# A change to a kernel

A Trainium2 kernel in raw Bass. Each change is traced through the code before it is run; then its result is given, and at the end why.

## The inputs

From the reference program:

~~~python
D_MODEL = 1024
BATCH = 1
SEQ = 512
DEPTH = 2
MEM_LEN = 256
SB_HEADS = 8
SB_HEAD_DIM = 64
SB_WIDTH = SB_HEADS * SB_HEAD_DIM
SB_BLOCK = 128
GDN_HEADS = 4
GDN_HEAD_DIM = 128
GDN_WIDTH = GDN_HEADS * GDN_HEAD_DIM
GDN_CHUNK = 64
CONV_WIDTH = 4
MIX_WIDTH = SB_WIDTH + GDN_WIDTH
OFF_SB = 3 * SB_WIDTH
OFF_GQKV = OFF_SB + 3 * GDN_WIDTH
OFF_GZ = OFF_GQKV + GDN_WIDTH
OFF_GA = OFF_GZ + GDN_HEADS
N_IN = OFF_GA + GDN_HEADS
XATTN_HEADS = 4
XATTN_HEAD_DIM = D_MODEL // XATTN_HEADS
D_FF = 2816
RMS_EPS = 1e-6
L2_EPS = 1e-6
F32 = jnp.float32
HEAD_DIM = 64
D_MIX = D_MODEL
N_HEADS_FOX = D_MIX // (2 * HEAD_DIM)
N_HEADS_DIL = D_MIX // (2 * HEAD_DIM)
D_FOX = N_HEADS_FOX * HEAD_DIM
D_DIL = N_HEADS_DIL * HEAD_DIM
N_IN_2 = 4 * D_FOX + N_HEADS_FOX + 4 * D_DIL
PLE_DIM = 256
ROPE_THETA = 500000.0
ROPE_DIM = HEAD_DIM // 4
DILATED_PATTERNS = ((128, 1), (512, 4), (2048, 16))
BLOCK = 128
EPS = 1e-6
NEG = -1e30
FORGET_BIAS_INIT = 3.0
_drawn_inputs = setup_inputs
def setup_inputs(seed=0):
    out = dict(first_inputs(seed))
    for name, value in second_inputs(seed + 1).items():
        if name != "x":
            out[name + "_2"] = value
    return out
def setup_inputs(seed=0):
    import zlib
    import numpy as np
    out = dict(_drawn_inputs(seed))
    spreads = {}
    factors = {'ffn1_norm': 4.939,
     'sb_out_norm': 4.295,
     'gdn_out_norm': 6.884,
     'xattn_norm': 8.0,
     'mem_norm': 8.0,
     'ffn2_norm': 7.545,
     'final_norm': 3.119,
     'norm_g_2': 3.229,
     'b_f_2': 47.808,
     'qk_norm_g_2': 5.925,
     'ple_norm_g_2': 12.395}
    for name, (base, spread) in spreads.items():
        noise = np.random.default_rng([zlib.crc32(name.encode()), seed]).standard_normal(out[name].shape)
        drawn = base * np.exp(spread * noise) if base else spread * noise
        out[name] = jnp.asarray(drawn.astype(out[name].dtype))
    for name, factor in factors.items():
        out[name] = (out[name] * factor).astype(out[name].dtype)
    return out
~~~

## The kernel

This version passes the check below. Parts that the changes do not touch are left out, as marked.

~~~python
import numpy as np
import concourse.bass as bass
from concourse import mybir
F32 = mybir.dt.float32
F32R = mybir.dt.float32r
I32 = mybir.dt.int32
ALU = mybir.AluOpType
ACT = mybir.ActivationFunctionType
AX = mybir.AxisListType
P = 128
D = 1024
S = 512
# ... lines 13 to 16 left out
F = 2816
# ... lines 18 to 22 left out
SB_HEADS, SB_DIM = 8, 64
GD_HEADS, GD_DIM = 4, 128
XA_HEADS, XA_DIM = 4, 256
HEADS2, DIM2 = 8, 64
ROPE_DIM, ROPE_THETA = 16, 500000.0
LEVELS = 7
HALF = P // 2
# ... lines 30 to 40 left out
    at, off = {}, 0
    for name, n in parts:
        at[name] = (off, n)
# ... lines 44 to 54 left out
def constants():
    c = np.zeros((P, N_CON), np.float32)
    def put(name, a):
        at, n = CON[name]
        c[:, at:at + n] = a
    r = np.arange(P)
    row, col = r[:, None], r[None, :]
# ... lines 62 to 70 left out
        at = CON["levels"][0] + n * HALF
        c[:, at:at + HALF] = (i // (2 * b) == j // (2 * b)) & (i // b % 2 == 1) & (j // b % 2 == 0)
    at = CON["levels"][0] + (LEVELS - 1) * HALF
    c[:, at:at + HALF] = i == j
    half = ROPE_DIM // 2
# ... lines 76 to 92 left out
        at = CON["dilated"][0] + (TB - 1 - n) * P
# ... lines 94 to 97 left out
class Signal:
    def __init__(self, k, name, count):
        self.sem, self.base = k.semaphore(name), k.claim(name, count)
    def at(self, n):
        return self.sem, self.base + n
# ... lines 103 to 123 left out
class Kernel:
    RAWS, HIGHS, BANKS = 3, 2, 4
    PARTS = (4, 2)
    def __init__(self, nc, slabs):
# ... lines 128 to 131 left out
        keep = self.keep
# ... lines 133 to 155 left out
        self.ps = nc.alloc_psum_tensor("banks", [P, 8, S], F32)
# ... lines 157 to 161 left out
        self.bank_free = nc.alloc_semaphore("bank_free")
# ... lines 163 to 198 left out
    def at(self, name, shape, offset, dt=F32):
        return self.nc.alloc_sbuf_tensor_at(name, shape, dt, offset=offset)
    def scratch(self, name, shape, offset, dt=F32):
        return self.at(name, shape, self.region + offset, dt)
    def keep(self, name, shape, dt=F32):
        t = self.at(name, shape, self.top, dt)
        self.top += -(-int(np.prod(shape[1:])) * 4 // 32) * 32
        return t
    def claim(self, what, n=1):
        at = self.counts.get(what, 0)
# ... lines 209 to 211 left out
        at, size = CON[name]
# ... lines 213 to 237 left out
    def load(self, sp, g):
        if g < len(self.order):
# ... lines 240 to 242 left out
            to, of = self.raw[:, g % self.RAWS, 0:w], self.slabs[at][:, 0:w]
            if half:
                to = to.rearrange("p (s w) -> p s w", s=2)
                of = self.slabs[at:at + 2, :, half[0] * w // 2:(half[0] + 1) * w // 2].rearrange("s p w -> p s w")
# ... lines 247 to 255 left out
    def low(self, dve, g):
        if g < len(self.order):
            w = self.order[g][1]
            dve.wait_ge(self.hi_ready, g + 1)
            self.nc.vector.tensor_tensor(self.wl[:, g % self.RAWS, 0:w], self.raw[:, g % self.RAWS, 0:w],
                                         self.wh[:, g % self.HIGHS, 0:w].bitcast(F32), ALU.subtract) \
                .then_inc(self.split_done, 1)
# ... lines 263 to 266 left out
        ins = self.nc.vector.tensor_tensor(self.wl[:, g % self.RAWS, t], self.raw[:, g % self.RAWS, t],
                                           self.wh[:, g % self.HIGHS, t].bitcast(F32), ALU.subtract)
        if half:
            ins.then_inc(self.split_done, 1)
    def weights(self, g):
        return lambda at, n=P: (self.wh[:, g % self.HIGHS, at:at + n], self.wl[:, g % self.RAWS, at:at + n])
# ... lines 273 to 312 left out
class NextX:
# ... lines 314 to 335 left out
    def low(self, dve, c):
        k = self.k
        dve.wait_ge(k.xh_ready, self.x0 + c + 1)
        k.nc.vector.scalar_tensor_tensor(out=self.x[1][:, c, :], in0=k.h[:, c, :], scalar=self.gain[:, c:c + 1],
                                         in1=self.x[0][:, c, :].bitcast(F32), op0=ALU.mult, op1=ALU.subtract) \
            .then_inc(k.x_ready, 1)
# ... lines 342 to 361 left out
        mm = nc.tensor.matmul(k.ps[:, 7, :], k.ones[:], k.sumsq[:], start=True, stop=True)
# ... lines 363 to 476 left out
    def __init__(self, slabs, at, width, moving, evac, kind="pair", extra=None, before=None):
        self.slabs, self.at, self.width, self.moving, self.evac = slabs, at, width, moving, evac
        self.kind, self.extra, self.before = kind, extra, before
class Job:
    def __init__(self, n, sem, value):
        self.n, self.bank, self.sem, self.value = n, n % Kernel.BANKS, sem, value
class Project(Stage):
# ... lines 484 to 490 left out
        self.jobs = []
# ... lines 492 to 506 left out
        for jobs in self.jobs[s:]:
# ... lines 508 to 572 left out
    def pair(self, pe, r, s, fresh, early):
        k, w = self.k, self.k.weights(self.g0 + s)
        xh, xl, cols = r.moving
# ... lines 576 to 595 left out
    def tokens(self, pe, r, s):
        k, w = self.k, self.k.weights(self.g0 + s)
        xh, xl, cols = r.moving
        blocks = cols // P
        for tb in range(blocks):
# ... lines 601 to 608 left out
    def wide(self, pe, r, s, i):
        k = self.k
        xh, xl, cols = r.moving
        jobs, second = self.jobs[s + 1 - i % 2], i % 2
        for tb, job in enumerate(jobs):
# ... lines 614 to 627 left out
        job, half = self.jobs[s + 1 - i % 2][0], FC // 2
# ... lines 629 to 636 left out
    def gate(self, pe, r, s, fresh, i):
# ... lines 638 to 640 left out
        jobs = self.jobs[s]
# ... lines 642 to 645 left out
        def gate(out):
# ... lines 647 to 668 left out
class CopyOut(Evacuation):
    def __init__(self, dest, rows, cols=S, scale=None, then=None):
        self.dest, self.rows, self.cols, self.scale, self.then = dest, rows, cols, scale, then
# ... lines 672 to 676 left out
    def vector(self, k, dve, jobs, n, i):
        to, of = self.dest[:, 2 * i + n, 0:self.cols], k.ps[:, jobs[n].bank, 0:self.cols]
# ... lines 679 to 684 left out
class TokensOut(Evacuation):
    def __init__(self, dest, columns):
        self.dest, self.columns = dest, columns
    def vector(self, k, dve, jobs, n, i):
        of = k.ps[:, jobs[n].bank, :].rearrange("p (t c) -> p t c", c=2 * P)
        to = self.dest[:, 2 * n:2 * n + 2, i * 2 * P:(i + 1) * 2 * P]
        r = self.columns[:, 2 * n:2 * n + 2].unsqueeze(2).broadcast_to([P, 2, 2 * P])
        ins = k.nc.vector.tensor_tensor(to, of, r, ALU.mult)
# ... lines 693 to 697 left out
        to = self.dest[:, n, i // 2 * S:(i // 2 + 1) * S]
# ... lines 699 to 721 left out
        to = (self.silu, self.hid)[n][:, i % 2, :]
# ... lines 723 to 744 left out
        self.next_x, self.gate, self.product = next_x, gate, product
# ... lines 746 to 792 left out
class LoadX(Stage):
# ... lines 794 to 797 left out
    def sync(self, sp):
        k, (xT, fin, con, par1, par2) = self.k, self.sources
        rows = xT.rearrange("(c p) s -> c p s", p=P)
# ... lines 801 to 861 left out
class Store(Stage):
    def __init__(self, k, out, gated):
        self.k, self.out, self.jobs, self.last = k, out, [jobs[1] for jobs in gated.jobs], gated.jobs[-1]
    def sync(self, sp):
        k, rows = self.k, self.out.rearrange("(c p) s -> c p s", p=P)
# ... lines 867 to 869 left out
        for half in range(2):
# ... lines 871 to 875 left out
    at, n = PAR1[name]
    return k.par1[:, l, at:at + n]
def par2(k, l, name):
    at, n = PAR2[name]
    return k.par2[:, l, at:at + n]
class HeadNorm(Side):
    PAIRS, BUFFERS = 4, 3
    def __init__(self, k, jobs, sq, tables, at):
        self.k, self.jobs, self.sq, self.tables = k, jobs, sq, tables
# ... lines 885 to 910 left out
    def low(self, p):
        return self.sq_lo[p % self.BUFFERS][:]
# ... lines 913 to 915 left out
        nc, ps = self.k.nc, self.k.ps
# ... lines 917 to 938 left out
        nc, ps = self.k.nc, self.k.ps
# ... lines 940 to 972 left out
        nc, ps = self.k.nc, self.k.ps
# ... lines 974 to 991 left out
class TokenProducts(Side):
# ... lines 993 to 995 left out
        self.both = k.scratch("token_w", [P, KC, P], offset, F32R)
        self.rows = k.scratch("token_rows", [P, S], offset + 8192)
# ... lines 998 to 1002 left out
        self.rows_ready = Signal(k, "tokenproducts_rows_ready", 1)
        self.turned_ready = Signal(k, "tokenproducts_turned_ready", 1)
        self.copied = Signal(k, "tokenproducts_copied", 1)
    def gpsimd(self, pool):
        pool.wait_ge(self.k.slab_used, self.of.g0)
        self.k.nc.gpsimd.memset(self.both[:].bitcast(F32), 0.0).then_inc(self.zeroed.sem, 1)
    def scalar(self, act, s):
        if s == 0:
            act.wait_ge(*self.zeroed.at(1))
            self.k.nc.scalar.activation(self.both[:, :, 0:8], self.w, ACT.Copy).then_inc(self.hi_ready.sem, 1)
    def vector(self, dve, s):
# ... lines 1014 to 1018 left out
        elif s == 2:
            dve.wait_ge(*self.ready.at(1))
            nc.vector.tensor_tensor(self.rows[:], self.k.ps[:, 6, :], self.k.rstd[:], ALU.mult) \
              .then_inc(self.rows_ready.sem, 1)
# ... lines 1023 to 1025 left out
    def tensor(self, pe, s):
# ... lines 1027 to 1035 left out
        elif s == 4:
            pe.wait_ge(*self.rows_ready.at(1))
# ... lines 1038 to 1041 left out
class ForgetGates(Side):
# ... lines 1043 to 1050 left out
        self.rows_ready = Signal(k, "forgetgates_rows_ready", 1)
# ... lines 1052 to 1059 left out
    def vector(self, dve, s):
# ... lines 1061 to 1070 left out
        elif s == 6:
# ... lines 1072 to 1075 left out
            nc.vector.tensor_copy(copies, a.unsqueeze(2).broadcast_to([P, TB, 3, H])).then_inc(self.soft_ready.sem, 1)
        elif s == 7:
            chain = Chain(dve, self.chained, 4)
            sums = k.ps[:, 6, :]
            dve.wait_ge(*self.rows_ready.at(1))
            to = self.key_sum[:, P:P + S]
            chain(nc.vector.tensor_copy(to, sums))
            for at in (32, 96):
                low = slice(at, at + 32)
                chain(nc.vector.tensor_tensor(to[low], sums[low], to[low].bitcast(F32), ALU.subtract))
            nc.vector.tensor_copy(self.key_sum[:, 0:P], self.key_sum[:, P:2 * P])
    def tensor(self, pe, s):
        if s == 7:
# ... lines 1089 to 1093 left out
            mm.then_inc(self.rows_ready.sem, 1)
class SplitInput(Side):
    def __init__(self, k, src, hi, lo, buf, after):
        self.k, self.src, self.hi, self.lo, self.buf, self.after = k, src, hi, lo, buf, after
# ... lines 1098 to 1102 left out
    def scalar(self, act, s):
        if s == 1:
            act.wait_ge(*self.landed.at(16))
            self.k.nc.scalar.activation(self.hi[:], self.buf[:], ACT.Copy).then_inc(self.hi_ready.sem, 1)
# ... lines 1107 to 1114 left out
UNITS = TB * GD_HEADS
# ... lines 1116 to 1139 left out
class Mixer(Stage):
    PAIRS = SB_HEADS // 2
    BATCH = ((), (0,), (1, 2, 3, 4, 5), (6, 7, 8, 9, 10))
    def __init__(self, k, l, x, qk, v, raw, z, ab, tokens, memT, gain, kt):
        self.k, self.l, self.x, self.qk, self.v, self.raw, self.z, self.tokens = k, l, x, qk, v, raw, z, tokens
        self.memT, self.mem_gain = memT, gain
        at = hbm(STREAM1, l * SLABS1, "gdn")
# ... lines 1147 to 1184 left out
        H, pairs = SB_HEADS, self.PAIRS
        self.z_ready, self.clamped, self.exp_done = signal("sb_z", pairs), signal("sb_clamped", H), signal("sb_exp", H)
# ... lines 1187 to 1200 left out
        self.kb_ready, self.turned, self.kept = signal("gd_kb", TB), signal("gd_turned", TB), signal("gd_kept", TB)
# ... lines 1202 to 1219 left out
    def of(self, a, c):
# ... lines 1221 to 1239 left out
    def gpsimd(self, pool):
# ... lines 1241 to 1271 left out
        for g in range(2):
            for r in range(2):
                rows, units = self.rows(r), self.group(g)
# ... lines 1275 to 1289 left out
    def rows(self, r):
        return slice(HALF * r, HALF * r + HALF)
# ... lines 1292 to 1302 left out
    def tensor(self, pe):
        k, nc, ps = self.k, self.k.nc, self.k.ps
# ... lines 1305 to 1331 left out
        def values(p):
# ... lines 1333 to 1338 left out
            for b in range(TB):
                n = S - b * P
                for c in range(2):
                    at = KEY_AT[c][b]
                    mm = nc.tensor.matmul(ps[64 * c:64 * c + 64, 2, b * P:S],
                                          v[:, b, (2 * p + c) * SB_DIM:(2 * p + c + 1) * SB_DIM],
                                          self.prob[:, at:at + n], start=b == 0, stop=b == TB - 1,
                                          skip_group_check=True)
# ... lines 1347 to 1368 left out
        for b in (2, 3):
            pe.wait_ge(k.bank_free, self.banks_ready[b])
# ... lines 1371 to 1375 left out
        pe.wait_ge(k.bank_free, self.banks_ready[0])
        v_block(2)
        v_block(3).then_inc(k.slab_used, 1)
        for p in range(self.PAIRS):
            slab_ready(2 * p)
            if p == 0:
                pe.wait_ge(k.bank_free, self.banks_ready[1])
                slab(0, 8, 16)
                pe.wait_ge(k.bank_free, self.v_ready[1])
# ... lines 1385 to 1417 left out
    def tensor_rows(self, pe, c):
# ... lines 1419 to 1432 left out
        if c >= 2:
            pe.wait_ge(*self.kept.at(c - 1))
# ... lines 1435 to 1450 left out
            nc.tensor.transpose(self.bank(grow)[:, h, :], self.heads(4, c)[:, h, :], k.c("ident"))
        pe.wait_ge(*self.kb_ready.at(c + 1))
        for h in range(GD_HEADS):
            mm = nc.tensor.transpose(self.bank(brow)[:, h, :], self.heads(8, c)[:, h, :], k.c("ident"))
# ... lines 1455 to 1461 left out
    def tensor_product(self, pe, n, g):
        nc = self.k.nc
        if n == 0:
            pe.wait_ge(*(self.kept, self.vb_kept)[g].at(3))
# ... lines 1466 to 1469 left out
        units = range(8 * g, 8 * g + 8)
        for u in units:
            for r in range(2):
                rows = self.rows(r)
# ... lines 1474 to 1476 left out
    def tensor_change(self, pe, n, g):
# ... lines 1478 to 1481 left out
        for u in range(8 * g, 8 * g + 8):
            for r in range(2):
                rows = self.rows(r)
                mm = nc.tensor.matmul(self.change_bank(g)[rows, u - 8 * g, :], self.m1[rows, u, :],
                                      self.odd(self.dh[rows, u:u + 1, :], n), start=True, stop=True,
                                      skip_group_check=True)
# ... lines 1488 to 1572 left out
    def scalar(self, act):
        k, nc, g = self.k, self.k.nc, self.gates
        soft, raw, sc = self.soft, self.raw, self.scores()
        def exps(p):
            for c in range(2):
                act.wait_ge(*self.clamped.at(2 * p + c + 1))
                nc.scalar.activation(self.head(soft, c), self.head(soft, c), ACT.Exp).then_inc(self.exp_done.sem, 1)
        def logs(p):
            for c in range(2):
                act.wait_ge(*self.exp_done.at(2 * p + c + 1))
# ... lines 1583 to 1608 left out
        for to, of in ((self.tail, "neg_tail"), (self.full, "neg_ones")):
            nc.scalar.activation(to[:], k.c(of), ACT.Copy).then_inc(self.signs.sem, 1)
# ... lines 1611 to 1613 left out
        for p in range(self.PAIRS):
# ... lines 1615 to 1631 left out
            if p == 0:
                act.wait_ge(*g.sums.at(1))
                act.wait_ge(*g.kend_sum.at(1))
                nc.scalar.activation(g.bg[:], k.ps[:, 2, 0:UNITS], ACT.Exp).then_inc(g.exps.sem, 1)
                nc.scalar.activation(g.egl[:], k.ps[:, 2, UNITS:2 * UNITS], ACT.Exp).then_inc(g.exps.sem, 1)
# ... lines 1637 to 1680 left out
        for c in range(TB):
            act.wait_ge(*self.w_ready.at(c + 1))
            nc.scalar.activation(self.of(self.kbg, c), self.bank(c), ACT.Copy).then_inc(self.w_copied.sem, 1)
# ... lines 1684 to 1688 left out
    def scalar_rows(self, act, c):
# ... lines 1690 to 1692 left out
        nc.scalar.activation(self.of(self.egrow, c), self.bank(grow), ACT.Exp).then_inc(self.egrow_done.sem, 1)
    def scalar_decay(self, act, c):
        nc = self.k.nc
        act.wait_ge(*self.diff_done.at(c + 1))
        nc.scalar.activation(self.of(self.dec, c), self.of(self.dec, c), ACT.Exp).then_inc(self.dec_exp.sem, 1)
    def scalar_keep(self, act, c, part):
# ... lines 1699 to 1702 left out
        to, col = (self.kend, g.kend) if part else (self.kbg, g.bg)
# ... lines 1704 to 1706 left out
        if part:
            ins.then_inc(self.kept.sem, 1)
# ... lines 1709 to 1716 left out
    def vector(self, dve):
        k, nc, g = self.k, self.k.nc, self.gates
        soft, raw, ps, sc = self.soft, self.raw, self.k.ps, self.scores()
# ... lines 1720 to 1742 left out
        def v_out(n):
# ... lines 1744 to 1747 left out
            of = ps[:, 2 - 2 * n, :].rearrange("p (t c) -> p t c", c=2 * P)
            r = k.rcol[:, 2 * n:2 * n + 2].unsqueeze(2).broadcast_to([P, 2, 2 * P])
            nc.vector.tensor_tensor(self.v[:, 2 * n:2 * n + 2, 2 * P:4 * P], of, r, ALU.mult).then_inc(k.bank_free, 1)
# ... lines 1751 to 1792 left out
        for p in range(self.PAIRS):
# ... lines 1794 to 1811 left out
            if p == 0:
                dve.wait_ge(*g.sums.at(1))
                nc.vector.tensor_copy(g.gsum[:], ps[:, 2, 0:UNITS]).then_inc(g.gc_kept.sem, 1)
# ... lines 1815 to 1872 left out
        ins = self.k.nc.vector.scalar_tensor_tensor(out=self.mem_lo[:, c, :], in0=self.mem[:, c, :],
                                                    scalar=self.mem_gain[:, c:c + 1],
                                                    in1=self.mem_hi[:, c, :].bitcast(F32),
                                                    op0=ALU.mult, op1=ALU.subtract)
# ... lines 1877 to 1898 left out
    def vector_lower(self, dve, c):
        nc, kk = self.k.nc, self.base(c)[2]
        lt, dec, low = self.of(self.lt, c), self.of(self.dec, c), slice(HALF, P)
# ... lines 1902 to 1917 left out
    def vector_unit(self, dve, c):
        ident, dh = self.mask(LEVELS - 1).unsqueeze(1).broadcast_to([P, GD_HEADS, HALF]), self.of(self.dh, c)
        dve.wait_ge(*self.dt_chain.at(c + 1))
        self.k.nc.vector.tensor_tensor(dh, ident, dh, ALU.subtract).then_inc(self.dt_ready.sem, 1)
    def vector_turn(self, dve, c):
        dve.wait_ge(*self.dt_ready.at(c + 1))
        self.k.nc.vector.transpose(self.of(self.d, c), self.of(self.dh, c)).then_inc(self.d_ready.sem, 1)
# ... lines 1925 to 1945 left out
    def vector_scan(self, dve):
        nc, H, g = self.k.nc, GD_HEADS, self.gates
        for c in range(TB):
            dve.wait_ge(*self.u_ready.at(c + 1))
            nc.vector.tensor_copy(self.of(self.vb, c), self.bank(4 + c)).then_inc(self.u_copied.sem, 1)
            self.memory_low(dve, KC // 2 + c)
        for c in range(TB):
            dve.wait_ge(*self.u_copied.at(c + 1))
            if c == 0:
                nc.vector.tensor_copy(self.vn[:, 0, :, :], self.of(self.vb, 0)).then_inc(self.vn_ready.sem, 1)
# ... lines 1956 to 1981 left out
class GdnNorm(Side):
# ... lines 1983 to 1992 left out
    def scalar(self, act, s):
# ... lines 1994 to 2016 left out
        elif s == 5:
            for c in range(4):
                act.wait_ge(*self.gated.at(c + 1))
                nc.scalar.activation(self.x[0][:, 4 + c, :], self.y[:, c, :], ACT.Copy).then_inc(self.hi_ready.sem, 1)
        elif s == 4:
            act.wait_ge(*self.mixer.normed.at(12))
            for c in range(4):
                nc.scalar.activation(self.x[0][:, c, :], self.mixer.o[:, c, :], ACT.Copy).then_inc(self.mixer.hi_ready.sem, 1)
# ... lines 2025 to 2067 left out
class MemoryStats(Side):
# ... lines 2069 to 2078 left out
    def scalar(self, act, s):
# ... lines 2080 to 2083 left out
        elif s == 4:
            act.wait_ge(*self.total.at(1))
            for n, (to, of) in enumerate(((k.mrow, k.ps[:, 6, 0:M]), (k.mcol, k.ps[:, 6, M:M + M // P]))):
                nc.scalar.activation(to[:], of, ACT.Ln, scale=1.0 / D, bias=EPS).then_inc(self.logged.sem, 1)
# ... lines 2088 to 2106 left out
class CrossAttend(Stage):
    TURNED = 6
    def __init__(self, k, slabs, x, queries, to, at, q, kt, v):
        self.k, self.x, self.queries, self.to, self.q, self.kt, self.v = k, x, queries, to, q, kt, v
# ... lines 2111 to 2113 left out
        self.jobs = [[Job(k.claim("job"), k.half_done, k.claim("half") + 1),
                      Job(k.claim("job"), k.slab_used, self.g0 + s + 1)] for s in range(2)]
        (a, b), (c, d) = ([job.bank for job in jobs] for jobs in self.jobs)
        self.units, B = XA_HEADS * TB, TB
# ... lines 2118 to 2121 left out
        self.mx, self.nm, self.sm, self.ri = (
            k.scratch(n, [P, B], at + 12288 + 32 * i)
            for i, n in enumerate(("row_max", "minus_row_max", "row_sum", "row_scale")))
        self.z_ready, self.max_ready, self.neg_ready = (Signal(k, f"attend_{n}", 16) for n in ("z", "max", "neg"))
        self.exp_done, self.inv_ready, self.p_ready = (Signal(k, f"attend_{n}", 16) for n in ("exp", "inv", "p"))
# ... lines 2127 to 2129 left out
        self.y_ready, self.hi_ready, self.lo_ready = (Signal(k, f"attend_{n}", 8) for n in ("y", "hi", "lo"))
# ... lines 2131 to 2136 left out
    def weights(self, u):
        return self.prob[:, u % TB, :]
    def col(self, a, u):
        return a[:, u % TB:u % TB + 1]
# ... lines 2141 to 2143 left out
    def tensor(self, pe):
        k, nc, ps = self.k, self.k.nc, self.k.ps
        xh, xl, _ = self.x
        def scores(h):
            pe.wait_ge(k.bank_free, self.queries_of(h))
            for u in range(TB * h, TB * h + TB):
                if u >= TB:
                    pe.wait_ge(*self.exp_done.at(u - 3))
                if h == 1 and u % TB == 2:
                    pe.wait_ge(k.bank_free, self.queries_of(2))
# ... lines 2154 to 2158 left out
        def slab(s):
            pe.wait_ge(k.split_done, self.g0 + s + 1)
            w = k.weights(self.g0 + s)
            for c, job in enumerate(self.jobs[s]):
                pe.wait_ge(k.bank_free, job.n - k.BANKS + 1)
# ... lines 2164 to 2167 left out
        def turn(h):
            if h == 0:
                pe.wait_ge(*self.exp_done.at(TB))
# ... lines 2171 to 2180 left out
        def out(h):
            pe.wait_ge(*self.pt_first.at(h + 1))
            pe.wait_ge(*self.pt_rest.at(h + 1))
            if h == 0:
                pe.wait_ge(k.bank_free, self.queries_of(3))
            elif h == 1:
                pe.wait_ge(*self.y_ready.at(2))
            elif h == 2:
                pe.wait_ge(*self.exp_done.at(self.units))
            else:
                pe.wait_ge(*self.y_ready.at(4))
# ... lines 2192 to 2211 left out
        pe.wait_ge(*self.y_ready.at(6))
    def scalar(self, act):
        k, nc, ps = self.k, self.k.nc, self.k.ps
        def exp(u):
# ... lines 2216 to 2218 left out
            nc.scalar.activation(self.weights(u), self.scores_of(u), ACT.Exp, bias=self.col(self.nm, u),
                                 accum_out=self.col(self.sm, u)).then_inc(self.exp_done.sem, 1)
        def scale(u):
            act.wait_ge(*self.inv_ready.at(u + 1))
            nc.scalar.activation(self.weights(u), self.weights(u), ACT.Copy, scale=self.col(self.ri, u)) \
# ... lines 2224 to 2230 left out
        def copy_first(h):
# ... lines 2232 to 2234 left out
            nc.scalar.activation(self.pt[:, h % 2, 0, :], ps[:, self.TURNED, :], ACT.Copy) \
              .then_inc(self.pt_first.sem, 1)
        def high(h):
            for c in (2 * h, 2 * h + 1):
                act.wait_ge(*self.y_ready.at(c + 1))
                nc.scalar.activation(self.to[0][:, c, :], k.sq[:, c % 2, :], ACT.Copy).then_inc(self.hi_ready.sem, 1)
# ... lines 2241 to 2254 left out
    def vector(self, dve):
        k, nc, ps = self.k, self.k.nc, self.k.ps
        def top(u):
            dve.wait_ge(*self.z_ready.at(u + 1))
            nc.vector.tensor_reduce(self.col(self.mx, u), self.scores_of(u), AX.X, ALU.max) \
              .then_inc(self.max_ready.sem, 1)
            dve.wait_ge(*self.max_ready.at(u + 1))
            if u >= TB:
                dve.wait_ge(*self.exp_done.at(u - 3))
            nc.vector.tensor_scalar(self.col(self.nm, u), self.col(self.mx, u), -1.0, None, ALU.mult) \
              .then_inc(self.neg_ready.sem, 1)
        def invert(u):
            dve.wait_ge(*self.exp_done.at(u + 1))
            if u >= TB:
                dve.wait_ge(*self.p_ready.at(u - 3))
            nc.vector.reciprocal(self.col(self.ri, u), self.col(self.sm, u)).then_inc(self.inv_ready.sem, 1)
        def soften(h):
            top(TB * h)
            for u in range(TB * h, TB * h + TB):
                if u % TB < TB - 1:
                    top(u + 1)
                invert(u)
        def queries(s):
            for n, job in enumerate(self.jobs[s]):
# ... lines 2279 to 2285 left out
        def take(h):
            dve.wait_ge(*self.o_ready.at(h + 1))
            for c in (2 * h, 2 * h + 1):
                if c >= 2:
                    dve.wait_ge(*self.lo_ready.at(c - 1))
                nc.vector.tensor_copy(k.sq[:, c % 2, :], ps[:, self.out_banks[h][c % 2], :]) \
                  .then_inc(self.y_ready.sem, 1)
        def low(h):
            for c in (2 * h, 2 * h + 1):
                dve.wait_ge(*self.hi_ready.at(c + 1))
                nc.vector.tensor_tensor(self.to[1][:, c, :], k.sq[:, c % 2, :], self.to[0][:, c, :].bitcast(F32),
                                        ALU.subtract).then_inc(self.lo_ready.sem, 1)
# ... lines 2298 to 2301 left out
        k.low(dve, self.g0 + 2)
# ... lines 2303 to 2308 left out
        low(0)
        take(1)
        copy_rest(3)
        low(1)
        take(2)
        low(2)
        k.low(dve, self.g0 + 3)
        take(3)
        low(3)
class AttendPairs(Stage):
    TURNED = 4
    OUT = 6
    UNITS = 3
    BLOCKS = ((0, 1), (2,), (3,))
    WIDTH = (384, 384, 512)
    def __init__(self, k, before, heads, slab, gates, to, at, scores, bias, value, table, gate):
        self.k, self.to, self.scores, self.bias, self.value, self.table, self.gate = k, to, scores, bias, value, table, gate
        self.before, self.heads, self.gates, self.n, self.x = before, heads, gates, len(before.slabs), to
        before.split_later = True
        self.ident = k.c("ident")
        self.banks_ready = k.counts["job"]
        assert k.BANKS == 4 and self.banks_ready % 4 == 2
        k.order.append((slab, SLAB))
        self.g0 = k.claim("slab")
        self.jobs = [Job(k.claim("job"), k.half_done, k.claim("half") + 1),
                     Job(k.claim("job"), k.slab_used, self.g0 + 1)]
        for c, job in enumerate(self.jobs):
            job.bank = self.OUT + c
        self.prob = k.scratch("weights", [P, 2 * sum(self.WIDTH)], at)
        self.pt = k.scratch("weights_turned", [P, 4, S], at + 10240)
        self.nm, self.sm, self.ri = (
            k.scratch(n, [P, 8], at + 24576 + 32 * i) for i, n in enumerate(("minus_row_max", "row_sum", "row_scale")))
# ... lines 2341 to 2349 stand in the diff
        self.part_ready = Signal(k, "attend_o", 24)
        self.y_ready = Signal(k, "attend_y", 8)
        self.hi_ready = Signal(k, "attend_hi", 8)
        self.lo_ready = Signal(k, "attend_lo", 8)
    def input_ready(self, pe, i):
        pe.wait_ge(*self.lo_ready.at(i + 1))
    def bank(self, u, c):
        return self.k.ps[:, 2 - 2 * (u % 2) + c, 0:self.WIDTH[u % self.UNITS]]
    def half(self, u, r):
        return self.k.ps[:, self.TURNED + r, :].rearrange("p (c t) -> p c t", c=2)[:, :, 0:self.WIDTH[u % self.UNITS] // 2]
    def kept(self, u, r):
        return self.pt[:, 2 * (u % 2) + r, :].rearrange("p (c t) -> p c t", c=2)[:, :, 0:self.WIDTH[u % self.UNITS] // 2]
# ... lines 2362 to 2369 stand in the diff
        n = u % self.UNITS
        at = 2 * sum(self.WIDTH[:n]) + c * self.WIDTH[n]
        return self.prob[:, at:at + self.WIDTH[n]]
    def blocks(self, u):
        at = 0
        for tb in self.BLOCKS[u % self.UNITS]:
            yield tb, slice(at, at + (tb + 1) * P)
# ... lines 2377 to 2385 stand in the diff
        def score(u):
# ... lines 2387 to 2400 stand in the diff
            for b in range(self.WIDTH[u % self.UNITS] // P):
                for r in range(2):
                    rows = slice(64 * r, 64 * r + 64)
                    mm = nc.tensor.transpose(self.half(u, r)[:, c, 64 * b:64 * b + 64],
                                             self.weights(u, c)[rows, b * P:(b + 1) * P],
                                             self.ident[rows, rows])
            mm.then_inc(self.turn_done.sem, 1)
        def out(u):
            p, n = divmod(u, self.UNITS)
            pe.wait_ge(*self.pt_a.at(u + 1))
            pe.wait_ge(*self.pt_b.at(u + 1))
            if n == 0 and p >= 2:
                pe.wait_ge(*self.y_ready.at(p - 1))
            elif n == 0:
                pe.wait_ge(k.bank_free, self.jobs[p].n + 1)
            for tb, at in self.blocks(u):
                for b in range(tb + 1):
                    t = at.start // 2 + 64 * b
                    for c in range(2):
                        mm = nc.tensor.matmul(k.ps[64 * c:64 * c + 64, self.out_bank(p), tb * P:(tb + 1) * P],
                                              self.value(p, c, b), self.both(u, c, t),
                                              start=tb == 0, stop=b == tb, skip_group_check=True)
            mm.then_inc(self.part_ready.sem, 1)
        def gate(c, a, b):
            w, (xh, xl) = k.weights(self.g0), self.x
# ... lines 2426 to 2432 left out
        pe.wait_ge(k.bank_free, self.banks_ready - 2)
        score(0)
        pe.wait_ge(k.bank_free, self.banks_ready)
        score(1)
        pe.wait_ge(k.split_done, self.g0 + 1)
        pe.wait_ge(*self.heads.parts.at(7))
        gate(0, 0, KC)
        score(2)
        gate(1, 0, KC // 2)
        for u in range(units):
            turn(u, 0)
# ... lines 2444 to 2449 stand in the diff
                out(u - 1)
        out(units - 1)
# ... lines 2452 to 2466 stand in the diff
        pool.wait_ge(*self.hi_ready.at(p + 1))
        self.k.nc.gpsimd.tensor_tensor(xl[:, p, :], self.k.sq[:, p % 2, :], xh[:, p, :].bitcast(F32), ALU.subtract) \
            .then_inc(self.lo_ready.sem, 1)
    def scalar(self, act):
        k, nc = self.k, self.k.nc
        xh, xl = self.to
        y, units, pairs = k.sq, HEADS2 * self.UNITS, HEADS2
        def exp(u):
            for c in range(2):
                act.wait_ge(*self.neg_ready.at(2 * u + c + 1))
                for tb, at in self.blocks(u):
                    w = self.weights(u, c)[:, at]
                    ins = nc.scalar.activation(w, w, ACT.Exp, scale=-1.0, bias=self.col(self.nm, tb, c),
                                               accum_out=self.col(self.sm, tb, c))
                ins.then_inc(self.exp_done.sem, 1)
        def keep(u):
# ... lines 2483 to 2490 stand in the diff
            nc.scalar.activation(xh[:, p, :], y[:, p % 2, :], ACT.Copy).then_inc(self.hi_ready.sem, 1)
        for side in self.before.sides:
            side.scalar(act, self.n)
        exp(0)
        exp(1)
        k.high(act, self.g0 + 1)
        exp(2)
        self.gates.scalar(k, act, self.jobs, 0, 1)
        for u in range(units):
            if u > 1 and u + 2 < units:
                exp(u + 2)
            keep(u)
            if u == 0:
                self.gates.scalar(k, act, self.jobs, 1, 1)
            elif u == 1:
                exp(3)
            if u % self.UNITS == 1 and u >= self.UNITS:
                high(u // self.UNITS - 1)
        high(pairs - 1)
        k.high(act, self.g0 + 2)
    def vector(self, dve):
        k, nc, ps = self.k, self.k.nc, self.k.ps
        xh, xl = self.to
        y, units, pairs = k.sq, HEADS2 * self.UNITS, HEADS2
        def top(u):
            dve.wait_ge(*self.z_ready.at(u + 1))
            if u >= 3:
                dve.wait_ge(*self.turn_done.at(2 * (u - 2)))
                dve.wait_ge(*self.exp_done.at(2 * (u - 2)))
            for c in range(2):
                for tb, at in self.blocks(u):
                    ins = nc.vector.tensor_tensor_reduce(self.weights(u, c)[:, at], self.bank(u, c)[:, at],
                                                         self.table(u // self.UNITS)[:, S - (tb + 1) * P:S],
# ... lines 2524 to 2539 stand in the diff
                dve.wait_ge(*self.part_ready.at(u - 1))
            nc.vector.tensor_copy(self.kept(u, 0), self.half(u, 0)).then_inc(self.pt_a.sem, 1)
        def take(p):
# ... lines 2543 to 2548 stand in the diff
            dve.wait_ge(self.jobs[n].sem, self.jobs[n].value)
            self.gates.vector(k, dve, self.jobs, n, 1)
        self.heads.by_sine(dve, self.n)
        top(0)
        top(1)
        self.heads.by_cosine(dve, self.n)
        for side in self.before.sides:
# ... lines 2556 to 2577 stand in the diff
        k.low(dve, self.g0 + 2)
class RopeTables(Side):
    MAGIC = 12582912.0
    STEPS = (6.28125, 1.9350051879882812e-03, 3.0199e-07)
    def __init__(self, k, pos, cos, sin, tables, at):
        self.k, self.pos, self.cos, self.sin, self.tables = k, pos, cos, sin, tables
# ... lines 2584 to 2591 left out
    def sync(self, sp):
        sp.wait_ge(self.k.slab_used, self.of.g0)
        sp.dma_start(self.pi[:], self.pos.broadcast_to([P, S])).then_inc(self.landed.sem, 16)
    def vector(self, dve, s):
# ... lines 2596 to 2600 left out
        elif s == 1:
# ... lines 2602 to 2613 left out
        elif s == 2:
            self.tables.make(self.k, dve, Chain(dve, self.chained, self.made))
        elif s == 3:
# ... lines 2617 to 2625 left out
class BiasTables:
    def __init__(self, k, at):
        self.causal = k.scratch("causal_wide", [P, S], at)
        self.dilated = k.c("dilated")
        self.pick = k.at("pick_head", [P, HEADS2], k.first_at, F32R)
        self.heads = k.at("heads64_r", [P, P], k.first_at + 64, F32R)
        self.rope = k.at("rope_r", [P, P], k.first_at + 576, F32R)
    def make(self, k, dve, chain):
# ... lines 2634 to 2636 left out
        for at in (0, 64):
            half = slice(at, at + 64)
            chain(nc.vector.tensor_tensor(self.pick[half], k.c("ident", at, HEADS2)[half],
                                          k.c("ident", at + 32, HEADS2)[half], ALU.add))
# ... lines 2641 to 2654 left out
    def at(self, name):
        return hbm(STREAM1, self.l * SLABS1, name)
# ... lines 2657 to 2672 left out
        at = self.at("sb_qk")
# ... lines 2674 to 2701 left out
class SecondLayer:
    def __init__(self, k, l, pT, cos, sin, tables):
# ... lines 2704 to 2708 left out
        self.gate = k.scratch("gate", [P, 8, S], 49152)
# ... lines 2710 to 2713 left out
    def at(self, name):
        return hbm(STREAM2, DEPTH * SLABS1 + self.l * SLABS2, name)
# ... lines 2716 to 2737 left out
    def mix(self):
        k, H, tables = self.k, HEADS2, self.tables
        def of(p, fox, dil):
# ... lines 2741 to 2806 left out
def ffn_slabs(w_in, w_out):
    gate, up = w_in[:, :F], w_in[:, F:]
# ... lines 2809 to 2821 left out
        at, n = table[name]
# ... lines 2823 to 2855 left out
    at = 0
# ... lines 2857 to 2875 left out
~~~

## The check

Each version is built for the chip and then run in the instruction-level simulator with its race detector on. The run must end, and the outputs must be finite and agree with the reference within bounds. A version can fail by a data race, a semaphore race, a deadlock, NaN or inf, wrong values, a read of memory that it has not written, or a refusal by the build. The simulator fills memory that was never written with NaN and refuses most reads of bytes that still belong to an earlier tile.

## Change 1, to the kernel above

~~~diff
--- before.py
+++ after.py
@@ -2341,9 +2341,9 @@
         self.z_ready = Signal(k, "attend_z", 24)
         self.neg_ready = Signal(k, "attend_neg", 48)
         self.exp_done = Signal(k, "attend_exp", 48)
-        self.inv_ready = Signal(k, "attend_inv", 24)
-        self.p_a = Signal(k, "attend_p", 24)
-        self.p_b = Signal(k, "attend_max", 24)
+        self.inv_ready = Signal(k, "attend_inv", 16)
+        self.rows_ready = Signal(k, "attend_p", 16)
+        self.gate_scaled = Signal(k, "attend_max", 16)
         self.turn_done = Signal(k, "attend_turned_a", 48)
         self.pt_a = Signal(k, "attend_pt_a", 24)
         self.pt_b = Signal(k, "attend_pt_first", 24)
@@ -2362,8 +2362,10 @@
     def both(self, u, c, t):
         n = 2 * (u % 2)
         return self.pt[:, n:n + 2, c * S // 2 + t:c * S // 2 + t + 64]
-    def by_scalar(self, u):
-        return u % self.UNITS == 1
+    def inverse_rows(self, u):
+        n = u + 1 if u % self.UNITS == 0 else u
+        b = 2 - 2 * (n % 2)
+        return self.k.ps[:, b:b + 2, S - P:S].rearrange("p r (t c) -> p r t c", t=2)
     def out_bank(self, p):
         return self.OUT + p % 2
     def weights(self, u, c):
@@ -2377,9 +2379,6 @@
             at += (tb + 1) * P
     def col(self, a, tb, c):
         return a[:, 2 * tb + c:2 * tb + c + 1]
-    def cols(self, a, u):
-        tbs = self.BLOCKS[u % self.UNITS]
-        return a[:, 2 * tbs[0]:2 * tbs[-1] + 2]
     def tensor(self, pe):
         k, nc = self.k, self.k.nc
         units, pairs = HEADS2 * self.UNITS, HEADS2
@@ -2387,14 +2386,31 @@
             p, n = divmod(u, self.UNITS)
             if u >= 2:
                 pe.wait_ge(*self.neg_ready.at(2 * (u - 1)))
+            if p and n == 2:
+                pe.wait_ge(*self.gate_scaled.at(2 * p - 1))
             for i, (tb, at) in enumerate(self.blocks(u)):
                 for c in range(2):
                     mm = self.scores(self.bank(u, c)[:, at], p, tb, c, i == 0)
             for c in range(2):
                 mm = self.bias(self.bank(u, c), p, n, c) or mm
             mm.then_inc(self.z_ready.sem, 1)
+        def rows(p, half):
+            u = self.UNITS * p + 2 * half
+            pe.wait_ge(*self.inv_ready.at(2 * p + half + 1))
+            if p:
+                pe.wait_ge(*self.gate_scaled.at(2 * p - half))
+            to = self.inverse_rows(u)
+            for t in range(2):
+                tb = 2 * half + t
+                for r in range(2):
+                    of = slice(64 * r, 64 * r + 64)
+                    for c in range(2):
+                        left = self.col(self.ri, tb, c)[of].broadcast_to([64, 64])
+                        mm = nc.tensor.matmul(to[64 * c:64 * c + 64, r, t, :], left, self.ident[of, of],
+                                              start=True, stop=True, skip_group_check=True)
+            mm.then_inc(self.rows_ready.sem, 1)
         def turn(u, c):
-            pe.wait_ge(*(self.p_a, self.p_b)[c].at(u + 1))
+            pe.wait_ge(*self.exp_done.at(2 * u + c + 1))
             if c == 0 and u >= 1:
                 pe.wait_ge(*self.pt_a.at(u))
                 pe.wait_ge(*self.pt_b.at(u))
@@ -2444,6 +2460,9 @@
             turn(u, 1)
             if u == 0:
                 gate(1, KC // 2, KC)
+            p, n = divmod(u, self.UNITS)
+            if n != 1:
+                rows(p, n // 2)
             if u + 3 < units:
                 score(u + 3)
             if u >= 1:
@@ -2452,15 +2471,7 @@
     def sync(self, sp):
         self.k.load(sp, self.g0 + 3)
     def gpsimd(self, pool):
-        for u in range(HEADS2 * self.UNITS):
-            pool.wait_ge(*self.inv_ready.at(u + 1))
-            for tb, at in self.blocks(u):
-                w = self.weights(u, 1)[:, at]
-                ins = self.k.nc.gpsimd.tensor_scalar(w, w, self.col(self.ri, tb, 1), None, ALU.mult)
-            ins.then_inc(self.p_b.sem, 1)
-            if u % self.UNITS == 1 and 2 * self.UNITS <= u < (HEADS2 - 1) * self.UNITS:
-                self.low(pool, u // self.UNITS - 2)
-        for p in range(HEADS2 - 3, HEADS2):
+        for p in range(HEADS2):
             self.low(pool, p)
     def low(self, pool, p):
         xh, xl = self.to
@@ -2483,8 +2494,6 @@
             act.wait_ge(*self.turn_done.at(2 * u + 2))
             if u >= 2:
                 act.wait_ge(*self.part_ready.at(u - 1))
-            if self.by_scalar(u):
-                nc.scalar.activation(self.kept(u, 0), self.half(u, 0), ACT.Copy).then_inc(self.pt_a.sem, 1)
             nc.scalar.activation(self.kept(u, 1), self.half(u, 1), ACT.Copy).then_inc(self.pt_b.sem, 1)
         def high(p):
             act.wait_ge(*self.y_ready.at(p + 1))
@@ -2524,16 +2533,17 @@
                                                          -1.0, 3e38, ALU.add, ALU.min,
                                                          accum_out=self.col(self.nm, tb, c))
                 ins.then_inc(self.neg_ready.sem, 1)
-        def invert(u):
+        def invert(p, half):
+            u, at = self.UNITS * p + 2 * half, slice(4 * half, 4 * half + 4)
             dve.wait_ge(*self.exp_done.at(2 * u + 2))
-            if u >= 3:
-                dve.wait_ge(*self.p_b.at(u - 2))
-            nc.vector.reciprocal(self.cols(self.ri, u), self.cols(self.sm, u)).then_inc(self.inv_ready.sem, 1)
-            dve.wait_ge(*self.inv_ready.at(u + 1))
-            for tb, at in self.blocks(u):
-                w = self.weights(u, 0)[:, at]
-                ins = nc.vector.tensor_scalar(w, w, self.col(self.ri, tb, 0), None, ALU.mult)
-            ins.then_inc(self.p_a.sem, 1)
+            if p:
+                dve.wait_ge(*self.rows_ready.at(2 * p + half - 1))
+            nc.vector.reciprocal(self.ri[:, at], self.sm[:, at]).then_inc(self.inv_ready.sem, 1)
+        def scale_gate(p, half):
+            gate = self.gate[:, p, half * S // 2:(half + 1) * S // 2].rearrange("p (t r c) -> p r t c", t=2, r=2)
+            dve.wait_ge(*self.rows_ready.at(2 * p + half + 1))
+            nc.vector.tensor_tensor(gate, gate, self.inverse_rows(self.UNITS * p + 2 * half), ALU.mult) \
+              .then_inc(self.gate_scaled.sem, 1)
         def keep(u):
             dve.wait_ge(*self.turn_done.at(2 * u + 2))
             if u >= 2:
@@ -2543,6 +2553,7 @@
             dve.wait_ge(*self.part_ready.at(self.UNITS * (p + 1)))
             if p >= 2:
                 dve.wait_ge(*self.lo_ready.at(p - 1))
+            dve.wait_ge(*self.gate_scaled.at(2 * p + 2))
             nc.vector.tensor_tensor(y[:, p % 2, :], ps[:, self.out_bank(p), :], self.gate[:, p, :], ALU.mult) \
               .then_inc(self.y_ready.sem, 1)
         def gate(n):
@@ -2556,22 +2567,26 @@
             if side is not self.heads:
                 side.vector(dve, self.n)
         dve.wait_ge(*self.heads.all_done())
-        invert(0)
         gate(0)
         top(2)
-        invert(1)
+        invert(0, 0)
         k.low_half(dve, self.g0 + 1, 0)
         for u in range(units):
             p, n = divmod(u, self.UNITS)
-            if not self.by_scalar(u):
-                keep(u)
+            keep(u)
             if u == 0:
                 k.low_half(dve, self.g0 + 1, 1)
                 gate(1)
             if u + 3 < units:
                 top(u + 3)
-            if u + 2 < units:
-                invert(u + 2)
+            if n == 0:
+                invert(p, 1)
+            elif n == 1:
+                scale_gate(p, 0)
+            else:
+                if p + 1 < pairs:
+                    invert(p + 1, 0)
+                scale_gate(p, 1)
             if n == 0 and p >= 1:
                 take(p - 1)
         take(pairs - 1)
~~~

### Trace

1. The diff in order.
   - Signals: `inv_ready` 24→16. `p_a` becomes `rows_ready` (16, "attend_p"), and `p_b` becomes `gate_scaled` (16, "attend_max").
   - `inverse_rows` gives columns 384:512 of two PSUM banks. `by_scalar` and `cols` go.
   - `score`: a `gate_scaled` wait for n=2, p≥1.
   - `rows(p, half)`: eight small matmuls. `turn` now waits on `exp_done`.
   - gpsimd: only the eight `low` calls remain.
   - scalar `keep`: bank 5 only.
   - vector: new `invert(p, half)` and `scale_gate`, an added wait in `take`, and `keep` for every unit.

2. Counts. `invert`, `rows` and `scale_gate` each run twice per pair over 8 pairs, so 16 each, equal to the claims. Order on each engine is (p,0),(p,1), so indices 2p+1 and 2p+2 are right. `gate_scaled.at(2 * p - half)` means (p-1, 1) for half 0 and (p-1, 0) for half 1.

3. Values. `left` is ri[64,1] broadcast to [64,64] and the moving operand is a 64×64 identity, so out[m,j]=ri[j]. It lands on partitions 64c, bank b+r, column 384+64t. `both` puts queries in the order r, then 64, within block tb. The gate view "(t r c)" over 256 columns addresses half*256+128t+64r+c. These agree. Scaling the gate by 1/sum equals scaling the weights, because output columns are queries.

4. Operands. The matmul reads SBUF fp32 and each instruction writes one bank. Row group r always goes to bank b+r, so these matmuls put no two row groups in one bank. `scale_gate` has one PSUM input and one SBUF input, legal by the Trainium skill's PSUM page (at most one tensor input from PSUM). `ri[:, 0:4]` covers tb 0 and 1, c 0 and 1; `ri[:, 4:8]` covers tb 2 and 3. All are written before `rows` reads them.

5. Can `ri` or `sm` be overwritten early? `invert(p,0)` waits rows_ready 2p-1 and `invert(p,1)` waits 2p: the previous readers of those columns. exp(3p+3) rewrites sm 0:4 after neg_ready of top(3p+3), which VectorE issues in trip 3p, after `invert(p,0)` in trip 3p-1. exp(3p+4) follows top(3p+4) in trip 3p+1, after `invert(p,1)` in trip 3p. VectorE is a strict FIFO, so both hold.

6. Weights slots. top(u) waits turn_done 2(u-2), meaning turn(u-3) has read the slot. turn(u,c) waits exp_done 2u+c+1. The removed gpsimd and VectorE scaling leaves no other writer. `kept(u,0)` keeps its turn_done and part_ready waits, and pt_a now rises by VectorE alone, in order.

7. Deadlock, by hand. Before the loop, gate(0), top(2), invert(0,0) needs exp(0): issued. Trip 0: invert(0,1) needs exp_done 6, from exp(2), before the scalar loop. Trip 1: scale_gate(0,0) needs rows(0,0) from TensorE trip 0. Trip 2: top(5) needs score(5), which needs gate_scaled 1, given in trip 1; scale_gate(0,1) needs rows(0,1), TensorE trip 2. Trip 3: invert(1,1) needs exp(5), scalar trip 3, whose top(5) ran in trip 2. Last trip 23: scale_gate(7,1), then take(7) waits gate_scaled 16. No cycle.

8. PSUM, half 0. `rows(p,0)` writes the banks of unit 3p+1 after inv_ready 2p+1. VectorE issued top(3p+1) and top(3p+2) before that invert, so these reads are over. The earlier reader in that bank, scale_gate(p-1,1), is covered by gate_scaled 2p. score(3p+5) spans 512 columns of it and waits gate_scaled 2p+1. score(3p+6) goes to the banks scale_gate(p,1) read, but is queued behind rows(p+1,0), which waits 2p+2. Ordered.

9. PSUM, half 1. `rows(p,1)` writes columns 384:512 of the banks of unit 3p+2. Its own top is over, since inv_ready 2p+2 follows it. Which later unit uses those banks? Unit 3p+4, same parity. For p=0: score(4) is issued in TensorE trip 1 into banks 2,3, columns 0:384. VectorE reads them in top(4), trip 1, after keep(1). rows(0,1) comes in TensorE trip 2 and writes banks 2,3.

10. Is top(4) ordered before rows(0,1)? Its wait is `inv_ready.at(2 * p + half + 1)` = 2, from invert(0,1), VectorE trip 0, earlier than top(4). p=0 has no gate_scaled wait. Ahead of it on TensorE: turn(2,·) waits exp_done 5 and 6 (exp(2)), pt_a 2 (keep(1), issued just before top(4)) and pt_b 2 (scalar keep(1)). score(4) waited neg_ready 6, top(2). out(0) waits pt_a 1 and pt_b 1 and an old bank_free value. None carries neg_ready 9 or 10, or exp(4).

11. Middle trip, p=3: rows(3,1) waits inv_ready 8 (trip 9) and gate_scaled 5 (scale_gate(2,0), trip 7). top(13) is in trip 10. turn(11,·) needs exp(11) and keep(10). Again nothing orders them. At p=7 unit 25 does not exist. So the hole stands for p=0..6.

12. Does it matter with disjoint columns? The Trainium skill's PSUM page says a TensorE write and a VectorE read of the same bank and quadrant collide even at disjoint columns, and that guarding must go by bank. Both accesses cover all four quadrants. out(3p) and sixteen transposes stand between score(3p+4) and the rows, so overlap in time may be rare, but keep(3p+1) releases turn(3p+2) and top(3p+4) together; no semaphore closes it.

13. Stage end. scale_gate(7,1) reads banks 0,1. The next stage's slab has its low part split by `k.low(dve, self.g0 + 2)` after take(7), and its high part follows high(7), which needs y_ready 8. The full-weight path is therefore behind the read; the inner waits of the next project are left out.

14. Weighing. Values, counts, space and progress come out right. The one fault found is a TensorE write and a VectorE read in one bank pair that nothing orders, at seven places. It is possible on some schedules rather than certain on all, and the bytes are disjoint, so a check by bytes or by actual overlap could miss it. The forecast is a PSUM bank conflict, first at rows(0,1) against top(4).

Verdict before the run: it fails with a data race (chance of passing: 42 in 100).

### Result

The version failed with a data race.

~~~text
PsumBankConflict: PSUM bank conflict (core 0): PE WRITE(banks) and the earlier DVE READ(banks) both use PSUM bank 2, partitions 0-31, and nothing orders them: the earlier instruction is DVE instruction #1638 and engine PE is only synchronized with DVE instructions through #1637.
Prior Instruction I-7616 : DVE TENSOR_TENSOR_REDUCE_ADD_MIN wait:S[attend_exp]>=36 out=[dt.float32@weights_251_set+768:[[2560, 128], [1, 384]], dt.float32@minus_row_max_253_set+4:[[8, 128], [1, 1]]] in=[dt.float32@banks_set+1024:[[4096, 128], [1, 384]], dt.float32@causal_wide_68_set+128:[[512, 128], [1, 384]], 300000000000000000000000000000000000000, -1] isa_opcode=174 verify=True op_name=TENSOR_TENSOR_REDUCE_ADD_MIN rd1_en=True subdim=0 shape=CustomDveShape.TTSS imm2=0.0 row=1 perf_max=0 stateful=False 
Current Instruction I-22257 :  PE Matmult wait:S[attend_inv]>=34 out=[dt.float32@banks_set+1408:[[4096, 64], [1, 64]]] in=[dt.float32@constants_59_set:[[2825, 64], [1, 64]], dt.float32@row_scale_255_set+4:[[8, 64], [0, 64]]] start_tensor_calc=True stop_tensor_calc=True tile_size=(64, 64) tile_position=(0, 0) 
~~~

## Trying a fix

Steps 9 and 10 found it: `attend_inv` >= 34 is rows(0,1), and DVE #1638, with `attend_exp` >= 36, is top(4) reading bank 2. A repair must carry `neg_ready` of unit 3p+4 to TensorE. Likewise, scale_gate(7,1) needs an edge before the stage's end.

~~~diff
--- before.py
+++ after.py
@@ -2398,4 +2398,6 @@
             u = self.UNITS * p + 2 * half
             pe.wait_ge(*self.inv_ready.at(2 * p + half + 1))
+            if half and p + 1 < pairs:
+                pe.wait_ge(*self.neg_ready.at(2 * (u + 3)))
             if p:
                 pe.wait_ge(*self.gate_scaled.at(2 * p - half))
@@ -2469,4 +2471,5 @@
                 out(u - 1)
         out(units - 1)
+        pe.wait_ge(*self.gate_scaled.at(2 * pairs))
     def sync(self, sp):
         self.k.load(sp, self.g0 + 3)
~~~

For half 1, `u + 3` is 3p+5, so the wait covers both halves of top(3p+4), whose score precedes it on TensorE; the largest count is 46 of 48. The final wait guards banks 0 and 1, since `low_half` splits slab g0+1 early and the next stage likely starts on `lo_ready` 1. Neither closes a cycle. A left-out reader or writer of these banks or of the gate remains the main risk. Chance of passing: 84 in 100.

The patched version passed the check.

The run confirms that the two waits leave no fault for this check; the patched version was not run on a chip. The `neg_ready` wait cures the reported fault and gives up the overlap of `rows(p, 1)` with `top(3p+4)`. "A repair must carry `neg_ready`" is too strict: any edge that puts `rows(p, 1)` after `top(3p+4)` serves, and `exp_done` of that unit, which follows its `neg_ready`, is one. The final `gate_scaled` wait was not tested alone. "scale_gate(7,1) needs an edge" rests on left-out lines, as the forecast's "likely" admits, so that wait may be surplus. No other printed place needs mending.

## Why change 1 failed

The deciding rule is the Trainium skill's PSUM page: two engines in one bank and quadrant collide even at disjoint columns, so each write needs order after the other engine's newest access to any column of that bank in the same quadrants.

Before the change this stage wrote these banks only in `score`. `score(u)` waits for `neg_ready.at(2 * (u - 1))`, which covers `top(u - 2)`, the last reader there. `rows(p, 1)` writes the banks that `score(3p+4)` has just filled, and none of its waits covers `top(3p+4)`; `rows(p, 0)` is covered by its `inv_ready` and `gate_scaled` waits.

A chip can raise `PSUM_COLLISION` and read wrong scores when the two overlap; not run.

The trace in hindsight. Steps 9 to 12 decided it, and they hold.

Step 13 is false about the slab. This stage claims one slab, `g0`, so the next stage's first slab is `g0 + 1`, and `k.low_half(dve, self.g0 + 1, 1)` issues its last low part in VectorE trip 0, long before `scale_gate(7, 1)`. The slab waits therefore do not put the next stage behind that read. Whether an input wait of the next stage does so for its first write to bank 0 or 1 stands in left-out lines; the patched version adds the edge in any case, and no run shows whether it was missing.

The result settles step 14's doubt that "a check by bytes or by actual overlap could miss it": this check works by bank and by ordering. The hole covers p=0 to 6, since `top(3p+4)` exists up to unit 22; only p=0 was reported. Step 8 did not name `score(3p+3)`, which shares banks with `scale_gate(p, 0)`; `top(3p+3)`, waiting on its `z_ready`, orders that pair.

To carry over. When a change parks a result in spare columns of a PSUM bank that another unit cycles through, list every other engine's reads and writes of any column of that bank in the same quadrants, and check that the newest one before and the next one after are both ordered against it, not only the accesses to the same columns.
